# A change to a kernel

A Trainium2 kernel in raw Bass. Each change is traced through the code before it is run; then its result is given, and at the end why.

## The inputs

From the reference program:

~~~python
D_MODEL = 1024
BATCH = 1
SEQ = 256
DEPTH = 2
DEC_BATCH = 8
DEC_SEQ = 4
PAST_LEN = 2048
PAGE_SIZE = 128
N_MIXERS = 2
N_A_LAYERS = (DEPTH + 1) // 2
N_B_LAYERS = DEPTH // 2
D_RNN = D_MODEL
N_RG_BLOCKS = 16
RG_BLOCK = D_RNN // N_RG_BLOCKS
RG_CONV_W = 4
RG_C = 8.0
D_CONV = D_MODEL
CONF_CONV_W = 31
N_KEYS = 128
N_EXPERTS = N_KEYS * N_KEYS
N_RHEADS = 8
D_KEY = 256
D_HALF = D_KEY // 2
TOPK = 16
EXPERT_BLOCK = 128
EPS = 1e-6
kernel_name = 'hawk_conformer_peer_hybrid_step'
~~~

The reference program's inputs, by name, type and shape:

~~~text
x_prompt: float32 [1, 256, 1024]
x_sample: float32 [8, 4, 1024]
state_rglru_h: float32 [1, 8, 1024]
state_rglru_conv: float32 [1, 8, 3, 1024]
state_conformer_conv: float32 [1, 8, 30, 1024]
norm_mix: float32 [2, 1024]
norm_ffn: float32 [2, 1024]
norm_final: float32 [1024]
rg_w_in: float32 [1, 1024, 2048]
rg_conv_w: float32 [1, 4, 1024]
rg_conv_b: float32 [1, 1024]
rg_w_a: float32 [1, 16, 64, 64]
rg_b_a: float32 [1, 1024]
rg_w_i: float32 [1, 16, 64, 64]
rg_b_i: float32 [1, 1024]
rg_lambda: float32 [1, 1024]
rg_w_out: float32 [1, 1024, 1024]
cf_w_pw1: float32 [1, 1024, 2048]
cf_b_pw1: float32 [1, 2048]
cf_dw_w: float32 [1, 31, 1024]
cf_dw_b: float32 [1, 1024]
cf_ln_g: float32 [1, 1024]
cf_ln_b: float32 [1, 1024]
cf_w_pw2: float32 [1, 1024, 1024]
cf_b_pw2: float32 [1, 1024]
peer_w_q: float32 [2, 1024, 2048]
peer_sub_keys: float32 [2, 8, 2, 128, 128]
peer_u: float32 [2, 16384, 1024]
peer_v: float32 [2, 16384, 1024]
~~~

## The kernel

This version passes the check below. Parts that the changes do not touch are left out, as marked.

~~~python
from contextlib import ExitStack
import concourse.bass as bass
from concourse import mybir
ALU = mybir.AluOpType
ACT = mybir.ActivationFunctionType
AX_X = mybir.AxisListType.X
F32 = mybir.dt.float32
F32R = mybir.dt.float32r
BF16 = mybir.dt.bfloat16
U32 = mybir.dt.uint32
P = 128
D = 1024
CH = D // P
TP = 256
NSEQ, SL = 8, 4
TS = NSEQ * SL
T = TP + TS
RG_W, CF_W = 4, 31
SIDE_TAPS = 14
HEADS, KEYS, TOPK = 8, 128, 16
GROUPS = 2 * HEADS
PICKS = HEADS * TOPK
EPS = 1e-6
RG_C = 8.0
LOWEST = -3.0e38
DEPTH = 2
SLOTS = 4
LEAD = 3
HT = 64
HS = 36
BLOCKS = ((0, HS), (HS, HT), (HT, HT + HS), (HT + HS, 2 * HT))
IN0, IN_N = 0, 16
# ... lines 33 to 35 left out
STREAM_V = ((104, 1), (136, 3), (232, 1), (264, 1))
# ... lines 37 to 51 left out
LAYER = layer_slabs()
SLABS = len(LAYER)
TOTAL = DEPTH * SLABS
PASSES = 5
PASS_HALF = (0, 1, 0, 1, 0)
PASS_ENDS = [max(r for r, s in enumerate(LAYER) if s[0] == "V" and s[3] == p) for p in range(PASSES)]
PASS_STARTS = [min(r for r, s in enumerate(LAYER) if s[0] == "V" and s[3] == p) for p in range(PASSES)]
V_AT = [r for r, s in enumerate(LAYER) if s[0] == "V"]
V_INDEX = {r: i for i, r in enumerate(V_AT)}
U_INDEX = {r: i for i, r in enumerate(r for r, s in enumerate(LAYER) if s[0] == "U")}
PAIRS = len(V_INDEX)
RAW = 6
POOL_END = 46
BY_POOL = [n % SLABS < POOL_END and not LEAD <= n % SLABS < Q0 + RAW + LEAD for n in range(TOTAL)]
GTOK = (12, 16, 12, 16)
GCH = [T // t for t in GTOK]
GATE0 = [sum(GCH[:b]) for b in range(4)]
GATES = sum(GCH)
ROUTED = 76
def gate_schedule():
    at = []
    for b in range(4):
        kind = [(s[0], s[2] // HT * 2 + (s[2] % HT >= HS)) if s[0] in "UV" else None for s in LAYER]
        made = max(r for r, k in enumerate(kind) if k == ("U", b))
        first = ROUTED if b == 0 else made + 1
        last = min(r for r, k in enumerate(kind) if k == ("V", b)) - 4
        if b == 1:
            first = min(r for r, k in enumerate(kind) if k == ("V", 0))
        room = [1.5 if LAYER[r][0] == "V" else 2.3 for r in range(first, last + 1)]
        total, done, r = sum(room), 0.0, first - 1
        for c in range(GCH[b]):
            while done <= total * c / GCH[b] and r < last:
                r += 1
                done += room[r - first]
            at.append(r)
    return at
ONEHOTS_AT = gate_schedule()
USE_IN, USE_Q, USE_U, USES = 0, 8, 8 + (Q_N - RAW) // 2, 8 + (Q_N - RAW) // 2 + 64
X_OUT, X_ALL = 8, 8 + 4 * PASSES
SUM_MIX, SUM_FFN, SUM_PIVOT, SUM_MEAN, SUM_VAR, SUM_FINAL = (0, 2), (1, 6), 3, 4, 5, 7
SQ_ACT = {0: 4, 1: 12, 2: 16, 5: 24, 6: 32, 7: 36}
SQ_DVE = {0: 4, 2: 5, 7: 6}
SRC_LRU, SRC_MIX, SRC_FFN, SRC_FINAL = 0, 2 * CH, (CH, 3 * CH), 4 * CH
PIVOT = 4
PUB_MIX, PUB_OUT, PUB_RAW, PUB_FFN = (0, 4), (1, 5), (2, 6), (3, 7)
READS = 2 * (CH - 1)
CF_STORES = 1 + CH
TERMS = 3
SCORED = 9
ADDED = 5
TURN_AT = (72, 74)
EXP_AT = (54, 67, 73)
PICKS_AT = (73, 75)
# ... lines 105 to 111 left out
NCOL = _n
EXT = TP + RG_W - 1 + NSEQ * (SL + RG_W - 1)
EXT_S = TP + RG_W - 1
ZEXT = TP + CF_W - 1 + NSEQ * (SL + CF_W - 1)
ZEXT_S = TP + CF_W - 1
ZROW = SL + CF_W - 1
def build(nc, x0, stream, cols_d, keys_d, blocks_d, cstate_d, y_d, h_d, rgc_d, cfp_d, cfs_d):
    with ExitStack() as ctx:
        def sb(name, shape, dt=F32):
            return ctx.enter_context(nc.sbuf_tensor(name, shape, dt))
        def sem(name):
            return ctx.enter_context(nc.semaphore(name))
        x = sb("x", [P, CH, T])
        act_hi = sb("act_hi", [P, CH, T], F32R)
        act_lo = sb("act_lo", [P, CH, T], F32R)
# ... lines 127 to 138 left out
        rstd = sb("rstd", [P, T])
# ... lines 140 to 145 left out
        flat = hidden[:, :, :].rearrange("p a t -> p (a t)")
        def view(base, lo, *dims):
            n = 1
            for d in dims:
                n *= d
            v = base[:, lo:lo + n]
            names = "abcd"[:len(dims)]
            if len(dims) > 1:
                v = v.rearrange(f"p ({' '.join(names)}) -> p {' '.join(names)}",
                                **dict(zip(names, dims)))
            return v
        CT = CH * T
# ... lines 158 to 164 left out
        z_ext = view(flat, 0, CH, ZEXT)
        wide_w = view(flat, CH * ZEXT, CH, SL, ZROW)
        CV0 = CH * ZEXT + CH * SL * ZROW
        cv = view(flat, CV0, CH, T)
        sq_cf = view(flat, CV0 + CT, CH, T)
        glu_gate = view(flat, CV0 + 2 * CT, 2, T)
        pivot = view(flat, CV0 + 2 * CT + 2 * T, T)
        mean = view(flat, CV0 + 2 * CT + 3 * T, T)
        var = view(flat, CV0 + 2 * CT + 4 * T, T)
        Q_SLOT, TOP_SLOT, SCORE_SLOT = 16, 44, 48
        q_t = view(flat, Q_SLOT * T, GROUPS, T)
        TOPS = (2 * GROUPS + 4) * TOPK
        scores = [view(flat, SCORE_SLOT * T + u * GROUPS * KEYS, (GROUPS, GROUPS, 4)[u], KEYS) for u in range(3)]
        top_v = [view(flat, TOP_SLOT * T + u * GROUPS * TOPK, (GROUPS, GROUPS, 4)[u], TOPK) for u in range(3)]
        top_i = [view(flat, TOP_SLOT * T + TOPS + u * GROUPS * TOPK, (GROUPS, GROUPS, 4)[u], TOPK).bitcast(U32)
                 for u in range(3)]
        A, B, C, E = 0, 2304, 4352, 6400
# ... lines 182 to 201 left out
        def onehot_views(b, buf):
            base, tok, n = 2 * (C, B)[buf], GTOK[b], BLOCKS[b][1] - BLOCKS[b][0]
            j = view(work_b, base, tok // 2, KEYS, 2)
            mask = view(work_b, base + tok * KEYS, tok // 2, n, 2)
            terms = [view(work_b, base + tok * (KEYS + (k + 1) * n), tok // 2, n, 2) for k in range(TERMS)]
            assert tok * (KEYS + (TERMS + 1) * n) <= 4096
            return j, mask, terms
        ps = ctx.enter_context(nc.psum_tensor("ps", [P, 8, 512], F32))
        LIN, NORM, GBANK, ACC = 0, 2, 2, 4
        SMP_BANK = 7
        def score_bank(u):
            return 2 + u % 5
        def out_bank(n):
            return (LIN, LIN + 1, ACC)[n % 3]
        def gate_bank(j):
            return (2, 3, 5, 6, 7)[j % 5]
        landed = [sem(f"landed_{k}") for k in range(SLOTS)]
        w_hi_ready = sem("w_hi_ready")
        lo_by_pool = sem("lo_by_pool")
        lo_by_dve = sem("lo_by_dve")
        slab_used = sem("slab_used")
        evacuated = [sem("evacuated_0"), sem("evacuated_1")]
# ... lines 224 to 228 left out
        x_updated = sem("x_updated")
# ... lines 230 to 235 left out
        src_ready = sem("src_ready")
        silu_ready = sem("silu_ready")
        act_hi_ready = sem("act_hi_ready")
        act_lo_ready = sem("act_lo_ready")
# ... lines 240 to 261 left out
        gated = sem("gated")
        g_hi_ready = sem("g_hi_ready")
        g_lo_ready = sem("g_lo_ready")
        step = sem("step")
        glu_ready = sem("glu_ready")
        wide_ready = sem("wide_ready")
        diag_ready = sem("diag_ready")
        tap_added = sem("tap_added")
        taps_read = sem("taps_read")
        side_ready = sem("side_ready")
        cv_ready = sem("cv_ready")
        centred = sem("centred")
        var_ready = sem("var_ready")
# ... lines 275 to 279 left out
        def pairs(v):
            return v.rearrange("p a (n two) -> p a n two", two=2)
        def per_token(v, shape):
            return v.rearrange("p (a two) -> p a two", two=2).unsqueeze(2).to_broadcast(shape)
        def of_token(v, t):
            return v[:, t // 2, :, t % 2]
        def col(name, c, n=1):
            return cols[:, COLS[name] + c:COLS[name] + c + n]
        def lo_ready(n):
            made = BY_POOL[:n + 1].count(BY_POOL[n])
            return (lo_by_pool if BY_POOL[n] else lo_by_dve), made
        def slots_of(r):
            e = LAYER[r][2] % HT
            return slice(e, e + (1 if LAYER[r][0] == "U" else 2))
        def block_of(r):
            e = LAYER[r][2]
            return 2 * (e // HT) + (e % HT >= HS)
# ... lines 297 to 333 left out
            def wide_weights():
                pool.wait_ge(slab_used, max(r for r in V_AT if block_of(r) == 2) + 1)
                pool.wait_ge(loaded, 16)
                nc.gpsimd.memset(wide_w, 0.0).then_inc(wide_ready, 1)
                pool.wait_ge(wide_ready, 1)
                taps = cols[:, COLS["cf_dw_w"]:COLS["cf_dw_w"] + CF_W * CH].rearrange("p (k c) -> p c k", c=CH)
                for t in range(SL):
                    nc.gpsimd.tensor_copy(wide_w[:, :, t, t:t + CF_W], taps).then_inc(wide_ready, 1)
# ... lines 342 to 350 left out
        def _(act):
            def tap_diagonals(c):
                for k in range(SIDE_TAPS):
                    if c:
                        act.wait_ge(tap_added, SIDE_TAPS * (c - 1) + k + 1)
                    nc.scalar.activation(diag[:, k, :], ident[:, :], ACT.Copy,
                                         scale=col("cf_dw_w", k * CH + c)).then_inc(diag_ready, 1)
# ... lines 358 to 370 left out
            def store_state(n):
                if n == 0:
                    act.wait_ge(evacuated[1], USES + USE_Q)
                    act.dma_start(cfp_d, z_ext[:, :, ZEXT_S - (CF_W - 1):ZEXT_S]).then_inc(stored, 16)
                elif n <= CH:
                    c = n - 1
                    act.dma_start(cfs_d[:, c], z_ext[:, c, ZEXT_S:ZEXT].rearrange(
                        "p (s w) -> p s w", s=NSEQ)[:, :, SL:]).then_inc(stored, 16)
            def split(n):
                if n >= TOTAL:
                    return
                m = n % SLOTS
                act.wait_ge(landed[m], 16 * (n // SLOTS) + 16)
                if n >= SLOTS:
                    act.wait_ge(slab_used, n - SLOTS + 1)
                nc.scalar.copy(w_hi[:, m, :], land[:, m, :]).then_inc(w_hi_ready, 1)
            def square(c, x_count):
                act.wait_ge(x_updated, x_count)
                nc.scalar.activation(sq[:, c, :], x[:, c, :], ACT.Square).then_inc(sq_act, 1)
            def root(n):
                act.wait_ge(summed, n + 1)
                nc.scalar.activation(rstd[:, :], ps[:, NORM, 0:T], ACT.Sqrt, bias=EPS,
                                     scale=1.0 / D).then_inc(std_ready, 1)
            def raw_hi(c, name, c0):
                nc.scalar.activation(act_hi[:, c, :], x[:, c, :], ACT.Copy,
                                     scale=col(name, c0 + c)).then_inc(act_hi_ready, 1)
            def publish(ready, base):
                for c in range(CH):
                    act.wait_ge(ready, base + c + 1)
                    nc.scalar.copy(act_hi[:, c, :], sq[:, c, :]).then_inc(act_hi_ready, 1)
            def layer(L):
                base = L * SLABS
                use = L * USES
                def used(r):
                    act.wait_ge(slab_used, base + r + 1)
                if L:
                    for c in range(4):
                        square(c, X_ALL * L - 3 + c)
                    root(SUM_MIX[L])
                    publish(src_ready, SRC_MIX)
                else:
                    act.wait_ge(loaded, 16)
                    for c in range(CH):
                        if c % 4 == 0:
                            act.wait_ge(x_in[c // 4], 16)
                        raw_hi(c, "norm_mix", 0)
# ... lines 417 to 425 left out
                if L == 0:
                    for n in range(IN_N):
# ... lines 428 to 430 left out
                        if n < CH:
                            c = n
                            if n == 0:
                                act.wait_ge(prefix_ready, 1)
                            act.wait_ge(evacuated[n % 2], use + USE_IN + n // 2 + 1)
                            w, b = col("rg_conv_w", c), col("rg_conv_b", c)
                            nc.scalar.activation(xc[:, c, 0:TP], ext[:, c, 0:TP], ACT.Identity, bias=b, scale=w)
# ... lines 438 to 463 left out
                    for k in range(2):
                        act.wait_ge(evacuated[k], use + USE_Q)
                    for half in range(2):
                        part = gate[:, 4 * half:4 * half + 4, :]
                        nc.scalar.activation(part, part, ACT.Gelu_apprx_tanh).then_inc(gelu_ready, 1)
                    publish(src_ready, SRC_LRU)
                else:
                    for n in range(IN_N):
                        split(base + IN0 + n + LEAD)
                        if n % 2:
                            tap_diagonals(n // 2)
                            continue
                        used(IN0 + n)
                        c = n // 2
                        if c >= 2:
                            act.wait_ge(evacuated[1], use + USE_IN + c - 1)
                        nc.scalar.activation(glu_gate[:, c % 2, :], ps[:, LIN, 0:T], ACT.Sigmoid,
                                             bias=col("cf_b_pw1", CH + c)).then_inc(evacuated[0], 1)
                        if c == CH - 1:
                            act.wait_ge(summed, SUM_PIVOT + 1)
                            nc.scalar.activation(pivot, ps[:, ACC, 0:T], ACT.Copy,
                                                 scale=1.0 / (PIVOT * P)).then_inc(std_ready, 1)
                        if c:
# ... lines 487 to 494 left out
                    act.wait_ge(var_ready, 1)
                    nc.scalar.activation(rstd[:, :], var, ACT.Sqrt, bias=EPS).then_inc(std_ready, 1)
                    for c in range(CH):
                        act.wait_ge(scaled, c + 1)
# ... lines 499 to 501 left out
                        act.wait_ge(silu_ready, c + 1)
                        nc.scalar.copy(act_hi[:, c, :], sq[:, c, :]).then_inc(act_hi_ready, 1)
                for n in range(OUT_N):
                    split(base + OUT0 + n + LEAD)
# ... lines 506 to 514 left out
                def scores_out(b):
                    for u in (2 * b, 2 * b + 1):
                        act.wait_ge(scored, SCORED * L + u + 1)
                        nc.scalar.copy(scores[u % 2][:, 4 * b:4 * b + 4, :].rearrange("p g k -> p (g k)"),
                                       ps[:, score_bank(u), :]).then_inc(scores_copied, 1)
                    if b == 3:
                        act.wait_ge(scored, SCORED * (L + 1))
                        nc.scalar.copy(scores[2].rearrange("p g k -> p (g k)"),
                                       ps[:, SMP_BANK, :]).then_inc(scores_copied, 1)
                for n in range(Q_N):
# ... lines 525 to 527 left out
                    if n == RAW - 1:
                        for c in range(CH):
# ... lines 530 to 532 left out
                            else:
                                used(Q0 + RAW - 1)
                            nc.scalar.copy(act_hi[:, c, :], sq[:, c, :]).then_inc(act_hi_ready, 1)
                    if n % 4 == 1 and n > 1:
                        scores_out(n // 4 - 1)
                    if n >= RAW:
                        used(Q0 + n)
                        nc.scalar.copy(q_t[:, n, :], ps[:, LIN + n % 2, 0:T]).then_inc(evacuated[n % 2], 1)
                    if L == 1:
                        store_state(n)
# ... lines 543 to 549 left out
                for r in range(UA0, SLABS):
                    kind = LAYER[r][0]
                    if r + 1 < SLABS and LAYER[r + 1][0] == "V":
                        v, b = V_INDEX[r + 1], block_of(r + 1)
                        ring = 2 * (v % 2)
                        if v >= 2:
                            act.wait_ge(slab_used, base + V_AT[v - 2] + 1)
                        elif L:
                            act.wait_ge(slab_used, base)
                        act.wait_ge(gated, GATES * L + GATE0[b] + GCH[b])
                        nc.scalar.copy(g_hi[:, ring:ring + 2, :],
                                       hidden[:, slots_of(r + 1), :]).then_inc(g_hi_ready, 1)
                    split(base + r + LEAD)
                    if r == PASS_STARTS[3] + 24 and L == 0:
                        act.dma_start(keys, keys_d[1]).then_inc(loaded_l, 16)
                        act.dma_start(cstate, cstate_d).then_inc(loaded_l, 16)
                    if r == UA0 + 1:
                        scores_out(3)
                    for u in range(2):
                        if r == PICKS_AT[u]:
# ... lines 570 to 578 left out
                    if kind == "U":
# ... lines 580 to 588 left out
                        nc.scalar.activation(hidden[:, e % HT, :], ps[:, LIN + U_INDEX[r] % 2, 0:T],
                                             ACT.Gelu_apprx_tanh).then_inc(evacuated[U_INDEX[r] % 2], 1)
            split(0)
            split(1)
# ... lines 593 to 598 left out
        def _(pe):
            def column_sum(src, ready, count, bank, chunks=CH):
                for c in range(chunks):
                    pe.wait_ge(ready, count + c + 1)
                    mm = nc.tensor.matmul(ps[:, bank, 0:T], ones[:, :], src[:, c, :],
                                          start=(c == 0), stop=(c == chunks - 1))
                mm.then_inc(summed, 1)
            def sum_chunk(c, start, stop):
                return nc.tensor.matmul(ps[:, NORM, 0:T], ones[:, :], sq[:, c, :], start=start, stop=stop)
            def late_sum(n, early):
                if early:
                    pe.wait_ge(sq_dve, SQ_DVE[n])
                    for c in range(4, CH):
                        sum_chunk(c, c == 4, False)
                else:
                    for c in range(4):
                        pe.wait_ge(sq_act, SQ_ACT[n] - 3 + c)
                        mm = sum_chunk(c, False, c == 3)
                    mm.then_inc(summed, 1)
            def three_terms(out, wsl, slot, hi, lo, start, stop):
                nc.tensor.matmul(out, w_hi[:, slot, wsl], hi, start=start, stop=False)
                nc.tensor.matmul(out, w_lo[:, slot, wsl], hi, start=False, stop=False)
                return nc.tensor.matmul(out, w_hi[:, slot, wsl], lo, start=False, stop=stop)
            def linear(n, bank, read, count, published=None, reads=False):
                ready, at = lo_ready(n)
                pe.wait_ge(ready, at)
                if count:
                    pe.wait_ge(read, count)
                for c in range(CH):
                    if published is not None:
                        pe.wait_ge(act_lo_ready, published * CH + c + 1)
                    mm = three_terms(ps[:, LIN + bank, 0:T], slice(c * P, c * P + P), n % SLOTS,
                                     act_hi[:, c, :], act_lo[:, c, :], c == 0, c == CH - 1)
                    if reads and c < CH - 1:
                        mm.then_inc(act_read, 1)
                mm.then_inc(slab_used, 1)
            def v_slab(L, r):
                n, p, v = L * SLABS + r, LAYER[r][3], V_INDEX[r]
                first, last = r == PASS_STARTS[p], r == PASS_ENDS[p]
# ... lines 638 to 641 left out
                def term(ii, c):
                    return three_terms(ps[:, ACC + c, 0:T], slice(ii * 512 + c * P, ii * 512 + c * P + P), m,
                                       g_hi[:, ring + ii, :], g_lo[:, ring + ii, :],
                                       first and ii == 0, last and ii == 1)
                if first or last:
                    for c in range(4):
                        if first and p:
                            pe.wait_ge(x_updated, X_ALL * L + X_OUT + 4 * (p - 1) + c + 1)
                        term(0, c)
                        mm = term(1, c)
                        if last and c < 3:
                            mm.then_inc(acc_done, 1)
                    mm.then_inc(slab_used, 1)
                else:
                    for ii in range(2):
# ... lines 657 to 659 left out
            def expand(L, b, c):
                g = GATES * L + GATE0[b] + c
                pe.wait_ge(onehots_ready, g + 1)
                if g >= 2:
                    pe.wait_ge(gated, g - 1)
                j, mask, terms = onehot_views(b, g % 2)
                n = BLOCKS[b][1] - BLOCKS[b][0]
                for t in range(GTOK[b]):
                    for k in range(TERMS):
                        mm = nc.tensor.matmul(ps[:, GBANK + g % 2, t * n:(t + 1) * n], of_token(j, t),
                                              of_token(terms[k], t), start=(k == 0), stop=(k == TERMS - 1))
                mm.then_inc(expanded, 1)
            def conv_taps(c):
                pe.wait_ge(glu_ready, c + 1)
                if c >= 2:
                    pe.wait_ge(taps_read, c - 1)
                for k in range(SIDE_TAPS):
                    pe.wait_ge(diag_ready, SIDE_TAPS * c + k + 1)
                    nc.tensor.matmul(ps[:, NORM + c % 2, 0:TP], diag[:, k, :], z_ext[:, c, k:k + TP],
                                     start=(k == 0), stop=(k == SIDE_TAPS - 1)).then_inc(tap_added, 1)
            def gate_blocks(c):
                if c == 0:
                    pe.wait_ge(loaded_l, 16 * 5)
                pe.wait_ge(conv_done, c + 1)
                for m in range(2):
                    j = 2 * c + m
                    if j >= 5:
                        pe.wait_ge(block_read, j - 4)
                    nc.tensor.matmul(ps[:, gate_bank(j), 0:T], blocks[:, m, c, :], xc[:, c, :],
                                     start=True, stop=True).then_inc(block_done, 1)
# ... lines 690 to 703 left out
            def score(L, b):
# ... lines 705 to 708 left out
                if b:
                    for k in range(2):
                        pe.wait_ge(evacuated[k], L * USES + USE_Q + 2 * b + 2 - RAW // 2)
                for u in (2 * b, 2 * b + 1):
                    if u >= 5:
# ... lines 714 to 724 left out
            def turn_picks(L, u):
                pe.wait_ge(consts_ready, 5)
                pe.wait_ge(picks_ready, 3 * L + u + 1)
                pe.wait_ge(scores_copied, SCORED * (L + 1))
                for kind in range(3):
                    mm = nc.tensor.transpose(ps[:, ACC + u, kind * P:kind * P + P], picks_tok[:, u, kind, :],
                                             ident[:, :])
                mm.then_inc(picks_turned, 1)
            def layer(L):
                base = L * SLABS
                use = L * USES
                if L:
                    late_sum(SUM_MIX[L], False)
                for n in range(IN_N):
                    if L:
                        linear(base + IN0 + n, n % 2, evacuated[n % 2], use + USE_IN + n // 2,
                               PUB_MIX[L] if n == 0 else None)
                    elif n < 3:
                        linear(IN0 + n, out_bank(n), None, 0, PUB_MIX[L] if n == 0 else None)
                    else:
                        linear(IN0 + n, out_bank(n), evacuated[(n - 3) % 2], USE_IN + (n - 3) // 2 + 1)
                    if L == 0 and n == 1:
                        for c in range(CH):
# ... lines 748 to 816 left out
        def _(dve):
            steps = [0]
            V = nc.vector
            def did(ins):
                steps[0] += 1
                ins.then_inc(step, 1)
            def settle():
                dve.wait_ge(step, steps[0])
            def invert(n):
                dve.wait_ge(std_ready, n + 1)
                did(V.reciprocal(rstd[:, :], rstd[:, :]))
                settle()
            def raw_lo(c, name, c0, published):
                dve.wait_ge(act_hi_ready, published * CH + c + 1)
                V.scalar_tensor_tensor(out=act_lo[:, c, :], in0=x[:, c, :], scalar=col(name, c0 + c),
                                       in1=act_hi[:, c, :].bitcast(F32), op0=ALU.mult,
                                       op1=ALU.subtract).then_inc(act_lo_ready, 1)
            def normed(name, c0, chunks=range(CH)):
                for c in chunks:
                    V.scalar_tensor_tensor(out=sq[:, c, :], in0=x[:, c, :], scalar=col(name, c0 + c),
                                           in1=rstd[:, :], op0=ALU.mult,
                                           op1=ALU.mult).then_inc(src_ready, 1)
            def publish(n, chunks=range(CH)):
                for c in chunks:
                    dve.wait_ge(act_hi_ready, n * CH + c + 1)
                    V.tensor_tensor(act_lo[:, c, :], sq[:, c, :], act_hi[:, c, :].bitcast(F32),
                                    ALU.subtract).then_inc(act_lo_ready, 1)
            def decay_columns():
                lam, s, e = col("rg_lambda", 0, CH), decay[:, 0, :], decay[:, 1, :]
# ... lines 846 to 849 left out
                settle()
                V.tensor_scalar(s, t[1], -1.0, None, ALU.mult).then_inc(decay_exp, 1)
                dve.wait_ge(decay_exp, 2)
                did(V.tensor_scalar(t[1], e, 2.0, None, ALU.add))
# ... lines 854 to 875 left out
            def seqs(v):
                return v.rearrange("p (s w) -> p s w", s=NSEQ)
            def rg_mixer():
                def evacuate(n):
                    c, out = n % CH, ps[:, out_bank(n), 0:T]
                    dve.wait_ge(slab_used, IN0 + n + 1)
                    if n < CH:
                        V.tensor_tensor(ext[:, c, RG_W - 1:EXT_S], out[:, 0:TP], rstd[:, 0:TP], ALU.mult)
                        ins = V.tensor_tensor(seqs(ext[:, c, EXT_S:EXT])[:, :, RG_W - 1:], seqs(out[:, TP:T]),
                                              seqs(rstd[:, TP:T]), ALU.mult)
                    else:
                        ins = V.tensor_tensor(gate[:, c, :], out, rstd[:, :], ALU.mult)
                    ins.then_inc(evacuated[n % 2], 1)
# ... lines 889 to 903 left out
                def squares(half):
                    h4 = slice(4 * half, 4 * half + 4)
                    dve.wait_ge(lru_act, CH + 4 * (half + 1))
                    did(V.tensor_tensor(tmp[:, h4, :], a_g[:, h4, :], a_g[:, h4, :], ALU.mult))
                    settle()
                    V.scalar_tensor_tensor(out=u_g[:, h4, :], in0=tmp[:, h4, :], scalar=1.0,
                                           in1=u_g[:, h4, :], op0=ALU.add,
                                           op1=ALU.mult).then_inc(lru_dve, 1)
# ... lines 912 to 934 left out
                for half in range(2):
# ... lines 936 to 952 left out
                    for c in range(4 * half, 4 * half + 4):
                        V.tensor_tensor(sq[:, c, :], r_h[:, c, :], gate[:, c, :],
                                        ALU.mult).then_inc(src_ready, 1)
                    publish(PUB_OUT[0], range(4 * half, 4 * half + 4))
                V.tensor_copy(h_last[:, :, 0:1], r_h[:, :, TP - 1:TP]).then_inc(states_ready, 1)
                V.tensor_copy(h_last[:, :, 1:],
                              r_h[:, :, TP:T].rearrange("p c (s w) -> p c s w", s=NSEQ)[:, :, :, SL - 1]
                              ).then_inc(states_ready, 1)
            def conformer():
                def glu(c):
                    dve.wait_ge(slab_used, SLABS + IN0 + 2 * c + 2)
                    dve.wait_ge(evacuated[0], USES + USE_IN + c + 1)
                    b = col("cf_b_pw1", c)
                    V.scalar_tensor_tensor(out=z_ext[:, c, CF_W - 1:ZEXT_S], in0=ps[:, LIN + 1, 0:TP],
                                           scalar=b, in1=glu_gate[:, c % 2, 0:TP],
                                           op0=ALU.add, op1=ALU.mult).then_inc(glu_ready, 1)
                    V.scalar_tensor_tensor(
                        out=seqs(z_ext[:, c, ZEXT_S:ZEXT])[:, :, CF_W - 1:],
                        in0=seqs(ps[:, LIN + 1, TP:T]), scalar=b, in1=seqs(glu_gate[:, c % 2, TP:T]),
                        op0=ALU.add, op1=ALU.mult).then_inc(evacuated[1], 1)
                def tap(c, k, dst, add):
                    return V.scalar_tensor_tensor(out=dst, in0=z_ext[:, c, k:k + TP],
                                                  scalar=col("cf_dw_w", k * CH + c), in1=add,
                                                  op0=ALU.mult, op1=ALU.add)
                def conv(c):
                    dve.wait_ge(glu_ready, c + 1)
                    dve.wait_ge(evacuated[1], USES + USE_IN + c + 1)
                    shape = [P, NSEQ, SL, ZROW]
                    did(V.tensor_tensor(conv_prod, seqs(z_ext[:, c, ZEXT_S:ZEXT]).unsqueeze(2).to_broadcast(shape),
# ... lines 982 to 997 left out
                    k = side[-1] + 1
                    tap(c, k, cv[:, c, 0:TP], ps[:, NORM + c % 2, 0:TP]).then_inc(taps_read, 1)
                    did(V.tensor_tensor(first, first, second, ALU.add))
                    did(V.tensor_scalar(cv[:, c, TP:T], cv[:, c, TP:T], col("cf_dw_b", c), None, ALU.add))
                    dve.wait_ge(taps_read, c + 1)
                    for k in range(k + 1, CF_W):
                        dst = (first, cv[:, c, 0:TP])[k % 2]
                        dve.wait_ge(step, steps[0] - 1)
                        did(tap(c, k, dst, dst))
                    settle()
                    V.tensor_tensor(cv[:, c, 0:TP], cv[:, c, 0:TP], first, ALU.add).then_inc(cv_ready, 1)
                def centre(c):
                    dve.wait_ge(std_ready, SUM_PIVOT + 1)
                    dve.wait_ge(cv_ready, c + 1)
                    V.tensor_tensor(cv[:, c, :], cv[:, c, :], pivot, ALU.subtract).then_inc(centred, 1)
                split_lo(SLABS + IN0 + LEAD)
                split_lo(SLABS + IN0 + 1 + LEAD)
                dve.wait_ge(wide_ready, 1 + SL)
                glu(0)
                for c in range(CH):
                    if c < CH - 1:
                        split_lo(SLABS + IN0 + 2 * c + 2 + LEAD)
                    if c < CH - 1:
                        glu(c + 1)
                    conv(c)
# ... lines 1023 to 1031 left out
                def level(c):
                    did(V.tensor_tensor(cv[:, c, :], cv[:, c, :], mean, ALU.subtract))
# ... lines 1034 to 1037 left out
                for c in range(CH):
                    V.tensor_tensor(cv[:, c, :], cv[:, c, :], rstd[:, :], ALU.mult).then_inc(scaled, 1)
                    if c + 2 < CH:
                        level(c + 2)
# ... lines 1042 to 1045 left out
            def add_projection(L):
                for n in range(OUT_N):
                    split_lo(L * SLABS + OUT0 + n + LEAD)
                    dve.wait_ge(slab_used, L * SLABS + OUT0 + n + 1)
                    bias = 0.0 if L == 0 else col("cf_b_pw2", n)
                    V.scalar_tensor_tensor(out=x[:, n, :], in0=ps[:, out_bank(n), 0:T], scalar=bias,
                                           in1=x[:, n, :], op0=ALU.add, op1=ALU.add).then_inc(x_updated, 1)
                    if 2 <= n < 2 + ADDED:
                        c = n - 1
                        dve.wait_ge(sq_act, SQ_ACT[SUM_FFN[L]] - CH + c + 1)
                        if ADDED * L + c > 1:
                            dve.wait_ge(sq_added, ADDED * L + c - 1)
                        V.tensor_tensor(sq[:, 0, :], sq[:, 0, :], sq[:, c, :], ALU.add).then_inc(sq_added, 1)
                    for c in (range(0, 5) if n == 6 else range(5, CH) if n == 7 else ()):
                        raw_lo(c, "norm_ffn", L * CH, PUB_RAW[L])
            def split_lo(n):
                if n >= TOTAL or BY_POOL[n]:
                    return
                k = n % SLOTS
                dve.wait_ge(w_hi_ready, n + 1)
                V.tensor_tensor(w_lo[:, k, :], land[:, k, :], w_hi[:, k, :].bitcast(F32),
                                ALU.subtract).then_inc(lo_by_dve, 1)
# ... lines 1068 to 1086 left out
            def second_level(L, u, next_lo):
                H = cand[u].shape[1]
# ... lines 1089 to 1159 left out
            def soften(L, u):
                H = cand[u].shape[1]
                out = picks_tok[:, u, 2, :] if u < 2 else picks_smp[:, 2, :]
                gates, total = out.rearrange("p (h k) -> p h k", h=H), head_sum[:, u * HEADS:u * HEADS + H]
                dve.wait_ge(exp_ready, 3 * L + u + 1)
                did(V.tensor_reduce(total, gates, AX_X, ALU.add))
                settle()
                did(V.reciprocal(total, total))
                settle()
                V.tensor_tensor(gates, gates, total.unsqueeze(2).to_broadcast([P, H, TOPK]),
                                ALU.mult).then_inc(picks_ready, 1)
# ... lines 1171 to 1186 left out
            def apply(L, b, c):
                g = GATES * L + GATE0[b] + c
                lo, hi = BLOCKS[b]
                if c == 0:
                    for k in range(2):
                        dve.wait_ge(evacuated[k], L * USES + USE_U + hi // 2)
                dve.wait_ge(expanded, g + 1)
                tok = hidden[:, lo % HT:lo % HT + hi - lo, c * GTOK[b]:(c + 1) * GTOK[b]]
                V.tensor_tensor(tok, ps[:, GBANK + g % 2, 0:GTOK[b] * (hi - lo)].rearrange(
                    "p (t i) -> p i t", t=GTOK[b]), tok, ALU.mult).then_inc(gated, 1)
            def add_acc(L, p):
                for c in range(4):
                    if c < 3:
                        dve.wait_ge(acc_done, 3 * (PASSES * L + p) + c + 1)
                    else:
                        dve.wait_ge(slab_used, SLABS * L + PASS_ENDS[p] + 1)
                    dst = x[:, 4 * PASS_HALF[p] + c, :]
                    V.tensor_tensor(dst, ps[:, ACC + c, 0:T], dst, ALU.add).then_inc(x_updated, 1)
            def peer(L):
                base = L * SLABS
                def raw_q(n):
                    dve.wait_ge(slab_used, base + Q0 + n + 1)
                    V.tensor_tensor(q_t[:, n, :], ps[:, out_bank(n), 0:T], rstd[:, :],
                                    ALU.mult).then_inc(raw_read, 1)
                for n in range(RAW):
# ... lines 1212 to 1222 left out
                def next_lo():
                    split_lo(lo_next[0])
                    lo_next[0] += 1
                def some_lo():
                    skipped[0] += 1
                    if skipped[0] % 4 == 0:
                        next_lo()
# ... lines 1230 to 1259 left out
                for r in range(first, SLABS):
# ... lines 1261 to 1275 left out
                        made += 1
                    if r in PASS_ENDS:
                        add_acc(L, PASS_ENDS.index(r))
                    if r == SLABS - 6:
                        dve.wait_ge(x_updated, X_ALL * L + X_OUT + 16)
                        V.tensor_tensor(sq[:, 4:8, :], x[:, 4:8, :], x[:, 4:8, :], ALU.mult).then_inc(sq_dve, 1)
                assert made == applied == GATES
            dve.wait_ge(loaded, 16)
            for c in range(CH):
                raw_lo(c, "norm_mix", 0, PUB_MIX[0])
            dve.wait_ge(x_in[1], 16)
            for c in range(4, CH):
                V.tensor_tensor(sq[:, c, :], x[:, c, :], x[:, c, :], ALU.mult).then_inc(sq_dve, 1)
# ... lines 1289 to 1298 left out
            did(V.tensor_copy(iota_a, iota[:, 0:TOPK].unsqueeze(2).to_broadcast([P, TOPK, TOPK])))
            settle()
            rg_mixer()
            add_projection(0)
            peer(0)
            did(V.memset(z_ext[:, :, 0:CF_W - 1], 0.0))
            invert(SUM_MIX[1])
            normed("norm_mix", CH)
            publish(PUB_MIX[1])
            dve.wait_ge(loaded_l, 16 * 7)
            for c in range(CH):
                did(V.tensor_copy(seqs(z_ext[:, c, ZEXT_S:ZEXT])[:, :, 0:CF_W - 1], cstate[:, c, :, :]))
            settle()
            conformer()
            add_projection(1)
# ... lines 1314 to 1316 left out
def _columns(v):
    return v.reshape(-1, CH, P).transpose(2, 0, 1).reshape(P, -1)
def _linear_slabs(w):
    return w.reshape(CH, P, -1, P).transpose(2, 1, 0, 3).reshape(-1, P, D)
def _layer_slabs(np, w_in, order, w_out, w_q, u, v):
    w_in = _linear_slabs(w_in)[order]
    u = u.reshape(P, P, CH, P).transpose(0, 3, 2, 1).reshape(2, HT, P, D)
    v = v.reshape(2, HT // 2, 2, P, 2, 512).transpose(0, 4, 1, 3, 2, 5).reshape(2, 2, HT // 2, P, D)
    mix = np.concatenate([v[0, 1][:, None], u[1].reshape(HT // 2, 2, P, D)], axis=1).reshape(-1, P, D)
    return [w_in, _linear_slabs(w_out), _linear_slabs(w_q), u[0], v[0, 0], mix, v[1, 0], v[1, 1]]
def kernel(**inputs):
# ... lines 1328 to 1359 left out
    args = [nc.dram_tensor(f"{k}_dram", v.shape, f32, kind="ExternalInput").ap() for k, v in arrays.items()]
    outs = {"y_t": (P, CH, T), "h_t": (P, CH, 1 + NSEQ), "rgc_t": (P, CH, 1 + NSEQ, RG_W - 1),
            "cfp_t": (P, CH, CF_W - 1), "cfs_t": (P, CH, NSEQ, CF_W - 1)}
    args += [nc.dram_tensor(f"{k}_dram", v, f32, kind="ExternalOutput").ap() for k, v in outs.items()]
# ... lines 1364 to 1373 left out
~~~

## The check

Each version is built for the chip and then run in the instruction-level simulator with its race detector on. The run must end, and the outputs must be finite and agree with the reference within bounds. A version can fail by a data race, a semaphore race, a deadlock, NaN or inf, wrong values, a read of memory that it has not written, or a refusal by the build. The simulator fills memory that was never written with NaN and refuses most reads of bytes that still belong to an earlier tile.

## Change 1, to the kernel above

~~~diff
--- before.py
+++ after.py
@@ -86,12 +86,13 @@
             at.append(r)
     return at
 ONEHOTS_AT = gate_schedule()
+LATE = (4, 5, 6, 7, 0, 1, 2, 3)
 USE_IN, USE_Q, USE_U, USES = 0, 8, 8 + (Q_N - RAW) // 2, 8 + (Q_N - RAW) // 2 + 64
 X_OUT, X_ALL = 8, 8 + 4 * PASSES
 SUM_MIX, SUM_FFN, SUM_PIVOT, SUM_MEAN, SUM_VAR, SUM_FINAL = (0, 2), (1, 6), 3, 4, 5, 7
 SQ_ACT = {0: 4, 1: 12, 2: 16, 5: 24, 6: 32, 7: 36}
 SQ_DVE = {0: 4, 2: 5, 7: 6}
-SRC_LRU, SRC_MIX, SRC_FFN, SRC_FINAL = 0, 2 * CH, (CH, 3 * CH), 4 * CH
+SRC_LRU, SRC_FFN, SRC_FINAL = 0, (CH, 2 * CH), 3 * CH
 PIVOT = 4
 PUB_MIX, PUB_OUT, PUB_RAW, PUB_FFN = (0, 4), (1, 5), (2, 6), (3, 7)
 READS = 2 * (CH - 1)
@@ -171,6 +172,7 @@
         pivot = view(flat, CV0 + 2 * CT + 2 * T, T)
         mean = view(flat, CV0 + 2 * CT + 3 * T, T)
         var = view(flat, CV0 + 2 * CT + 4 * T, T)
+        half_in = view(flat, CV0 + 2 * CT + 5 * T, T)
         Q_SLOT, TOP_SLOT, SCORE_SLOT = 16, 44, 48
         q_t = view(flat, Q_SLOT * T, GROUPS, T)
         TOPS = (2 * GROUPS + 4) * TOPK
@@ -213,6 +215,8 @@
             return 2 + u % 5
         def out_bank(n):
             return (LIN, LIN + 1, ACC)[n % 3]
+        def pair_bank(n):
+            return (LIN, LIN + 1, 6, 7)[n % 4]
         def gate_bank(j):
             return (2, 3, 5, 6, 7)[j % 5]
         landed = [sem(f"landed_{k}") for k in range(SLOTS)]
@@ -265,6 +269,7 @@
         step = sem("step")
         glu_ready = sem("glu_ready")
         wide_ready = sem("wide_ready")
+        gate_scaled = sem("gate_scaled")
         diag_ready = sem("diag_ready")
         tap_added = sem("tap_added")
         taps_read = sem("taps_read")
@@ -405,9 +410,10 @@
                     act.wait_ge(slab_used, base + r + 1)
                 if L:
                     for c in range(4):
+                        act.wait_ge(x_updated, X_ALL * L - 3 + c)
+                        raw_hi(c, "norm_mix", CH)
+                    for c in range(4):
                         square(c, X_ALL * L - 3 + c)
-                    root(SUM_MIX[L])
-                    publish(src_ready, SRC_MIX)
                 else:
                     act.wait_ge(loaded, 16)
                     for c in range(CH):
@@ -473,11 +479,11 @@
                         if n % 2:
                             tap_diagonals(n // 2)
                             continue
-                        used(IN0 + n)
+                        if n == 0:
+                            root(SUM_MIX[1])
                         c = n // 2
-                        if c >= 2:
-                            act.wait_ge(evacuated[1], use + USE_IN + c - 1)
-                        nc.scalar.activation(glu_gate[:, c % 2, :], ps[:, LIN, 0:T], ACT.Sigmoid,
+                        act.wait_ge(gate_scaled, c + 1)
+                        nc.scalar.activation(glu_gate[:, c % 2, :], glu_gate[:, c % 2, :], ACT.Sigmoid,
                                              bias=col("cf_b_pw1", CH + c)).then_inc(evacuated[0], 1)
                         if c == CH - 1:
                             act.wait_ge(summed, SUM_PIVOT + 1)
@@ -560,6 +566,10 @@
                         nc.scalar.copy(g_hi[:, ring:ring + 2, :],
                                        hidden[:, slots_of(r + 1), :]).then_inc(g_hi_ready, 1)
                     split(base + r + LEAD)
+                    if r == SLABS - 5 and L == 0:
+                        act.wait_ge(x_updated, X_OUT + 16)
+                        for c in range(4, CH):
+                            raw_hi(c, "norm_mix", CH)
                     if r == PASS_STARTS[3] + 24 and L == 0:
                         act.dma_start(keys, keys_d[1]).then_inc(loaded_l, 16)
                         act.dma_start(cstate, cstate_d).then_inc(loaded_l, 16)
@@ -619,16 +629,16 @@
                 nc.tensor.matmul(out, w_hi[:, slot, wsl], hi, start=start, stop=False)
                 nc.tensor.matmul(out, w_lo[:, slot, wsl], hi, start=False, stop=False)
                 return nc.tensor.matmul(out, w_hi[:, slot, wsl], lo, start=False, stop=stop)
-            def linear(n, bank, read, count, published=None, reads=False):
+            def linear(n, bank, read, count, published=None, reads=False, order=range(CH)):
                 ready, at = lo_ready(n)
                 pe.wait_ge(ready, at)
                 if count:
                     pe.wait_ge(read, count)
-                for c in range(CH):
+                for i, c in enumerate(order):
                     if published is not None:
-                        pe.wait_ge(act_lo_ready, published * CH + c + 1)
+                        pe.wait_ge(act_lo_ready, published * CH + i + 1)
                     mm = three_terms(ps[:, LIN + bank, 0:T], slice(c * P, c * P + P), n % SLOTS,
-                                     act_hi[:, c, :], act_lo[:, c, :], c == 0, c == CH - 1)
+                                     act_hi[:, c, :], act_lo[:, c, :], i == 0, i == CH - 1)
                     if reads and c < CH - 1:
                         mm.then_inc(act_read, 1)
                 mm.then_inc(slab_used, 1)
@@ -733,12 +743,18 @@
             def layer(L):
                 base = L * SLABS
                 use = L * USES
-                if L:
-                    late_sum(SUM_MIX[L], False)
                 for n in range(IN_N):
-                    if L:
-                        linear(base + IN0 + n, n % 2, evacuated[n % 2], use + USE_IN + n // 2,
-                               PUB_MIX[L] if n == 0 else None)
+                    if L and n == 0:
+                        linear(base + IN0, pair_bank(0), evacuated[0], use + USE_IN, PUB_MIX[L], order=LATE)
+                        late_sum(SUM_MIX[L], False)
+                    elif L and n == 1:
+                        linear(base + IN0 + n, pair_bank(n), evacuated[1], use + USE_IN)
+                    elif L and n < 4:
+                        linear(base + IN0 + n, pair_bank(n), x_updated, L * X_ALL)
+                    elif L and n % 2:
+                        linear(base + IN0 + n, pair_bank(n), evacuated[1], use + USE_IN + n // 2 - 1)
+                    elif L:
+                        linear(base + IN0 + n, pair_bank(n), gate_scaled, n // 2 - 1)
                     elif n < 3:
                         linear(IN0 + n, out_bank(n), None, 0, PUB_MIX[L] if n == 0 else None)
                     else:
@@ -826,8 +842,8 @@
                 dve.wait_ge(std_ready, n + 1)
                 did(V.reciprocal(rstd[:, :], rstd[:, :]))
                 settle()
-            def raw_lo(c, name, c0, published):
-                dve.wait_ge(act_hi_ready, published * CH + c + 1)
+            def raw_lo(c, name, c0, published, order=range(CH)):
+                dve.wait_ge(act_hi_ready, published * CH + order.index(c) + 1)
                 V.scalar_tensor_tensor(out=act_lo[:, c, :], in0=x[:, c, :], scalar=col(name, c0 + c),
                                        in1=act_hi[:, c, :].bitcast(F32), op0=ALU.mult,
                                        op1=ALU.subtract).then_inc(act_lo_ready, 1)
@@ -959,16 +975,26 @@
                               r_h[:, :, TP:T].rearrange("p c (s w) -> p c s w", s=NSEQ)[:, :, :, SL - 1]
                               ).then_inc(states_ready, 1)
             def conformer():
+                def gate_in(c):
+                    dve.wait_ge(slab_used, SLABS + IN0 + 2 * c + 1)
+                    if c >= 2:
+                        dve.wait_ge(evacuated[1], USES + USE_IN + c - 1)
+                    V.tensor_tensor(glu_gate[:, c % 2, :], ps[:, pair_bank(2 * c), 0:T], rstd[:, :],
+                                    ALU.mult).then_inc(gate_scaled, 1)
                 def glu(c):
                     dve.wait_ge(slab_used, SLABS + IN0 + 2 * c + 2)
+                    if c:
+                        dve.wait_ge(evacuated[1], USES + USE_IN + c)
+                    did(V.tensor_tensor(half_in, ps[:, pair_bank(2 * c + 1), 0:T], rstd[:, :], ALU.mult))
+                    settle()
                     dve.wait_ge(evacuated[0], USES + USE_IN + c + 1)
                     b = col("cf_b_pw1", c)
-                    V.scalar_tensor_tensor(out=z_ext[:, c, CF_W - 1:ZEXT_S], in0=ps[:, LIN + 1, 0:TP],
+                    V.scalar_tensor_tensor(out=z_ext[:, c, CF_W - 1:ZEXT_S], in0=half_in[:, 0:TP],
                                            scalar=b, in1=glu_gate[:, c % 2, 0:TP],
                                            op0=ALU.add, op1=ALU.mult).then_inc(glu_ready, 1)
                     V.scalar_tensor_tensor(
                         out=seqs(z_ext[:, c, ZEXT_S:ZEXT])[:, :, CF_W - 1:],
-                        in0=seqs(ps[:, LIN + 1, TP:T]), scalar=b, in1=seqs(glu_gate[:, c % 2, TP:T]),
+                        in0=seqs(half_in[:, TP:T]), scalar=b, in1=seqs(glu_gate[:, c % 2, TP:T]),
                         op0=ALU.add, op1=ALU.mult).then_inc(evacuated[1], 1)
                 def tap(c, k, dst, add):
                     return V.scalar_tensor_tensor(out=dst, in0=z_ext[:, c, k:k + TP],
@@ -1001,6 +1027,8 @@
                     did(V.tensor_scalar(cv[:, c, TP:T], cv[:, c, TP:T], col("cf_dw_b", c), None, ALU.add))
                     dve.wait_ge(taps_read, c + 1)
                     for k in range(k + 1, CF_W):
+                        if k == CF_W - 2 and c + 2 < CH:
+                            gate_in(c + 2)
                         dst = (first, cv[:, c, 0:TP])[k % 2]
                         dve.wait_ge(step, steps[0] - 1)
                         did(tap(c, k, dst, dst))
@@ -1011,8 +1039,11 @@
                     dve.wait_ge(cv_ready, c + 1)
                     V.tensor_tensor(cv[:, c, :], cv[:, c, :], pivot, ALU.subtract).then_inc(centred, 1)
                 split_lo(SLABS + IN0 + LEAD)
+                invert(SUM_MIX[1])
+                gate_in(0)
                 split_lo(SLABS + IN0 + 1 + LEAD)
                 dve.wait_ge(wide_ready, 1 + SL)
+                gate_in(1)
                 glu(0)
                 for c in range(CH):
                     if c < CH - 1:
@@ -1202,6 +1233,9 @@
                         dve.wait_ge(slab_used, SLABS * L + PASS_ENDS[p] + 1)
                     dst = x[:, 4 * PASS_HALF[p] + c, :]
                     V.tensor_tensor(dst, ps[:, ACC + c, 0:T], dst, ALU.add).then_inc(x_updated, 1)
+                    if L == 0 and p == PASSES - 1:
+                        for k in (() if c == 0 else (c - 1,) if c < 3 else (2, 3)):
+                            raw_lo(k, "norm_mix", CH, PUB_MIX[1], LATE)
             def peer(L):
                 base = L * SLABS
                 def raw_q(n):
@@ -1279,6 +1313,9 @@
                     if r == SLABS - 6:
                         dve.wait_ge(x_updated, X_ALL * L + X_OUT + 16)
                         V.tensor_tensor(sq[:, 4:8, :], x[:, 4:8, :], x[:, 4:8, :], ALU.mult).then_inc(sq_dve, 1)
+                    if r == SLABS - 4 and L == 0:
+                        for c in range(4, CH):
+                            raw_lo(c, "norm_mix", CH, PUB_MIX[1], LATE)
                 assert made == applied == GATES
             dve.wait_ge(loaded, 16)
             for c in range(CH):
@@ -1302,9 +1339,6 @@
             add_projection(0)
             peer(0)
             did(V.memset(z_ext[:, :, 0:CF_W - 1], 0.0))
-            invert(SUM_MIX[1])
-            normed("norm_mix", CH)
-            publish(PUB_MIX[1])
             dve.wait_ge(loaded_l, 16 * 7)
             for c in range(CH):
                 did(V.tensor_copy(seqs(z_ext[:, c, ZEXT_S:ZEXT])[:, :, 0:CF_W - 1], cstate[:, c, :, :]))
~~~

### Trace

1. Hunks in order.
- `LATE` is added, `SRC_MIX` removed, and `SRC_FFN`, `SRC_FINAL` move down by 8.
- `half_in` is a new view in `flat`; `pair_bank` gives banks 0, 1, 6, 7; `gate_scaled` is a new semaphore.
- ACT, layer 1: `raw_hi` on chunks 0..3, then squares; `root` moves after the first `split`; the Sigmoid runs in place on `glu_gate`. ACT, layer 0: `raw_hi(4..7)` at `SLABS - 5`.
- PE: `linear` takes `order`; layer 1's inputs get new banks and waits; `late_sum` follows slab 0.
- DVE: `raw_lo` takes `order`; `gate_in` is new; `glu` goes through `half_in`; `raw_lo` calls appear in `add_acc` and at `SLABS - 4`; `invert`, `normed` and `publish` leave the main line.

2. Arithmetic. Before, the linear saw x·w·rstd. Now it sees x·w, and `gate_in` and `glu` multiply by `rstd`, a per-token factor that commutes with the channel sum. The biases are added after scaling: `bias=col("cf_b_pw1", CH + c)` in the Sigmoid, `scalar=b, op0=ALU.add` in `glu`. The values agree.

3. src_ready. Eight LRU increments, then layer 0's FFN group from 8, layer 1's from 16, final from 24. With the mix group gone, (8, 16) and 24 match.

4. Publish counts. `PUB_MIX[1]` is 4, so the base is 32. ACT issues chunks 4,5,6,7 (33..36), then 0..3 (37..40). `LATE.index(4)+1` is 1, giving 33; chunk 0 gives 37; chunk 3 gives 40. DVE makes lows 4..7 first, then 0, 1, 2, 3 in the last pass. PE waits 32+i+1 while walking `LATE`, so each wait matches its chunk; start and stop follow `i`.

5. Are act_hi[4:8] and act_lo[4:8] overwritten while U slabs still read them? ACT first waits `x_updated` 8+16=24, which needs pass 3's last slab. `layer_slabs` puts every U slab before v[1,0] and v[1,1], and PE completes matmuls in program order, so U reads are over. DVE saw the same slab in `add_acc`. Chunks 4..7 of x are final then, as `PASS_HALF[4]` is 0. Closed.

6. Can that early wait stall everything? DVE at `SLABS - 6` already waits for its own 24, so pass 3's `add_acc` is at or before it. ACT has by then issued g_hi for `SLABS - 4` and split `SLABS - 2`. DVE's wait at `SLABS - 4` needs only the `raw_hi` calls. No cycle in the printed lines; peer's loop is partly left out.

7. Chunks 0..3. ACT waits 28-3+c = 25..28. DVE's `raw_lo(0)` follows the add of chunk 1 and waits 37, for which ACT needed x_updated 25; `raw_lo(2)` and `raw_lo(3)` follow all four adds. That ACT wait also covers DVE's own read-after-write on x. ACT must leave layer 0 first: split 298 needs slab_used 295, which PE reaches before the last pass is evacuated. No cycle.

8. Banks of layer 1's inputs.
- n=0 and 1 take banks 0 and 1 after all layer 0 evacuations.
- n=2 and 3 take 6 and 7, last used as accumulators; the wait is x_updated 28, all adds done.
- n=4 reuses bank 0, read by `gate_in(0)`: gate_scaled 1. n=6: 2. n=14 reuses bank 6 from n=10, c=5: 6. Right.
- n=5 reuses bank 1: evacuated[1] +1. n=7: +2. n=15 reuses bank 7 from n=11, c=5: +6. The increment is on `glu`'s last instruction, after its PSUM read. Right.

9. Bank 2. The early squares' partial sum stays open while slab 0 goes to bank 0; `first_mm` clears only its own bank, as the Trainium skill's PSUM page states. The squares are still made before `root`. `conv_taps(0)` starts bank 2 again only after glu_ready 1, behind `invert`, behind `root`'s read. Closed.

10. glu_gate. `gate_in(c+2)` waits evacuated[1] at c+1, so `glu(c)` has read the slot; the Sigmoid waits gate_scaled c+1; `glu` waits evacuated[0] c+1. At c=2 the value is 1, slot 0; at c=7 it is 6, for glu(5) on slot 1. Ordered both ways.

11. half_in. CV0 = 4464+1088 = 5552, plus 4608, plus 1440, gives 11600..11888 inside `flat`'s 64·288 = 18432, just past `var`. The views printed after it belong to the peer phase; others are left out. Written with `did` and `settle` before the reads; rewritten only after evacuated[1] c. That increment sits on the second reader, and the VectorE queue is strict FIFO per the Trainium skill's PSUM page. The passing code relies on the same form where `ext`'s first writer has no increment, and here the semaphore wait is present as well. `half_in` is plain SBUF fp32, legal for VectorE, and each multiply has only one PSUM input.

12. rstd lives longer now. Its next printed writer is ACT after var_ready, behind all eight `glu` calls.

13. Deadlock in the conformer? Start: slab 0, late_sum, `root`, `invert`, `gate_in(0)`, Sigmoid, ACT split 300, `split_lo` 300, `gate_in(1)`. The last waits slab n=2, which needs pool's low 298 and x_updated 28. If PE ran `conv_taps(0)` before n=2, it would wait for `glu(0)`, which follows `gate_in(1)`: a cycle. PE's placement of conv_taps is left out, so this stays open.

14. A middle trip. `gate_in(c+2)` in conv(c) needs n=2c+4: gate_scaled c+1, already reached. An interposed conv_taps(c+1) needs glu_ready c+2, done before conv(c), and taps_read c. ACT's wait for gate_scaled c+2 at n=2c+2 is met in conv(c-1), which needs only what ACT issues before n=2c+2. Last trip: c=5 calls `gate_in(7)`, needing n=14; c=6 and 7 skip. `step` counts are untouched, as `gate_in` does not use `did`.

15. Weighing. No race or wrong count is found. The riskiest new access is PE's write of banks 6 and 7 at n=2, 3, closed by the wait `x_updated, L * X_ALL`. The remaining doubt is the unseen position of `conv_taps(0)`, with conv and peer partly left out. The forecast is a pass.

Verdict before the run: it passes the check (chance of passing: 80 in 100).

### Result

The version passed the check. It also gave the right result on a Trainium2 chip.

## Why change 1 passed

A near version deadlocked:

~~~text
DeadlockException: Deadlock detected!
simulate(): machine quiescent with 19 timeline(s) still parked — deadlock:
  core 0 I-1316: parked on SemWait { wait: SyncWait { sync_type: semaphore, id: 104, ant_name: Some("w_hi_ready"), wait_mode: sem_ge_imm, wait_value: Some(330), wait_reg: None }, receive_overhead_ns: 35 }
  core 0 I-16844: parked on SemWait { wait: SyncWait { sync_type: semaphore, id: 153, ant_name: Some("glu_ready"), wait_mode: sem_ge_imm, wait_value: Some(1), wait_reg: None }, receive_overhead_ns: 12 }
[cut]
~~~

From that version to this one:

~~~diff
--- before.py
+++ after.py
@@ -1040,8 +1040,8 @@
                     V.tensor_tensor(cv[:, c, :], cv[:, c, :], pivot, ALU.subtract).then_inc(centred, 1)
                 split_lo(SLABS + IN0 + LEAD)
+                invert(SUM_MIX[1])
+                gate_in(0)
                 split_lo(SLABS + IN0 + 1 + LEAD)
                 dve.wait_ge(wide_ready, 1 + SL)
-                invert(SUM_MIX[1])
-                gate_in(0)
                 gate_in(1)
                 glu(0)
~~~

The tightest place is the start of layer 1. ACT first runs `split(base + IN0 + n + LEAD)` with n = 0, then `root(SUM_MIX[1])`, then `act.wait_ge(gate_scaled, c + 1)` for 1. Only after that, at n = 1, does it split slab 300.

In this version DVE runs `invert(SUM_MIX[1])` and `gate_in(0)` between the two `split_lo` calls. Slab 299 is already split, so `gate_in(0)` can raise `gate_scaled` to 1. ACT then splits 300, and DVE's second `split_lo`, which waits for `w_hi_ready` 301, can pass.

The near version put that `split_lo` first. DVE waits for 301, ACT waits for `gate_scaled` 1, and each needs the other's later instruction. The rule comes from the code: each engine meets its waits in program order.

The message shows the consequences. With 296 slabs per layer, the wait for 330 is likely Pool's, for slab 329, its next after 298. The wait for `glu_ready` 1 is likely PE's in `conv_taps(0)`, because `glu(0)` stands behind the blocked `split_lo`. The lines of the DVE and ACT pair are in the part cut off.

The near version on the chip: not run. The passing version also gave the right result on the chip.

The trace in hindsight. The forecast was right. Step 13 decided it: its start sequence sets `gate_in(0)`, Sigmoid, "ACT split 300, `split_lo` 300" in the only workable order. It did not say that swapping the DVE lines closes a cycle, and step 15 ranked the writes of banks 6 and 7 as riskier.

Step 1 is false in "`SRC_FFN`, `SRC_FINAL` move down by 8": `SRC_FFN` goes from (8, 24) to (8, 16), so its layer 0 entry stays; step 3 has it right.

Steps 5 and 6 lean partly on left-out `layer_slabs` and `peer` lines, step 11 on the unprinted shape of `hidden`. The result settles the doubt about where `conv_taps(0)` stands: its place closes no cycle with `gate_in(1)`.

To carry over. When a change makes one engine wait for a new product of another between two of its weight splits, list both engines' waits in program order and check that the product is made before the consumer asks for the later split.
